# Finer waits at the feed-forward entry and the output tail, with unused semaphores and a callback removed

A Trainium2 kernel in raw Bass, reviewed for correctness before it was run.

## The reference

~~~python
import math
import jax, jax.numpy as jnp
from jax import lax
import numpy as np
D_MODEL = 1024
BATCH = 1
SEQ = 1024
DEPTH = 1
DEC_BATCH = 1
DEC_SEQ = 32
PAST_LEN = 512
CHUNK = 64
N_HEADS = 16
N_KV_HEADS = 4
HEAD_DIM = 64
GROUP = N_HEADS // N_KV_HEADS
ROT_DIM = HEAD_DIM // 4
ROPE_THETA = 500000.0
WINDOW = 128
WIN_CHUNKS = WINDOW // CHUNK
ATTN_SCALE = HEAD_DIM ** -0.5
LRU_WIDTH = D_MODEL
LRU_BLOCKS = 16
LRU_BLOCK_DIM = LRU_WIDTH // LRU_BLOCKS
LRU_C = 8.0
CONV_W = 4
D_FF = -(-8 * D_MODEL // (3 * 256)) * 256
Q_W = N_HEADS * HEAD_DIM
KV_W = N_KV_HEADS * HEAD_DIM
N_IN = Q_W + 2 * KV_W + 2 * LRU_WIDTH + 2 * D_MODEL
IN_SPLITS = (Q_W, Q_W + KV_W, Q_W + 2 * KV_W, Q_W + 2 * KV_W + LRU_WIDTH, Q_W + 2 * KV_W + 2 * LRU_WIDTH)
RMS_EPS = 1e-6
NEG_INF = -1e30
kernel_name = "hybrid_swa_sink_rglru_streaming_step"
def rms_norm(x, g):
    x32 = x.astype(jnp.float32)
    y = x32 * lax.rsqrt(jnp.mean(x32 * x32, axis=-1, keepdims=True) + RMS_EPS)
    return (y * g.astype(jnp.float32)).astype(x.dtype)
def partial_rope(x, positions):
    freqs = ROPE_THETA ** (-jnp.arange(0, ROT_DIM, 2, dtype=jnp.float32) / ROT_DIM)
    ang = positions.astype(jnp.float32)[:, None] * freqs[None, :]
    cos = jnp.cos(ang)[None, :, None, :]
    sin = jnp.sin(ang)[None, :, None, :]
    xr = x[..., :ROT_DIM].astype(jnp.float32)
    x1, x2 = xr[..., : ROT_DIM // 2], xr[..., ROT_DIM // 2:]
    rot = jnp.concatenate([x1 * cos - x2 * sin, x2 * cos + x1 * sin], axis=-1)
    return jnp.concatenate([rot.astype(x.dtype), x[..., ROT_DIM:]], axis=-1)
def sink_attend(q, k, v, mask, sinks):
    s = jnp.einsum('bnqkgd,bnskd->bnkgqs', q, k).astype(jnp.float32) * ATTN_SCALE
    s = jnp.where(mask[None, :, None, None, :, :], s, NEG_INF)
    sink = sinks.astype(jnp.float32).reshape(N_KV_HEADS, GROUP)[:, :, None, None]
    m = jnp.maximum(jnp.max(s, axis=-1, keepdims=True), sink)
    p = jnp.exp(s - m)
    den = jnp.sum(p, axis=-1, keepdims=True) + jnp.exp(sink - m)
    p = (p / den).astype(v.dtype)
    return jnp.einsum('bnkgqs,bnskd->bnqkgd', p, v)
def shift_chunks(xb, j):
    if j == 0:
        return xb
    return jnp.concatenate([jnp.zeros_like(xb[:, :j]), xb[:, :-j]], axis=1)
def banded_window_attention(q, k, v, sinks):
    B, T = q.shape[:2]
    nc = T // CHUNK
    qb = q.reshape(B, nc, CHUNK, N_KV_HEADS, GROUP, HEAD_DIM)
    kb = k.reshape(B, nc, CHUNK, N_KV_HEADS, HEAD_DIM)
    vb = v.reshape(B, nc, CHUNK, N_KV_HEADS, HEAD_DIM)
    shifts = list(range(WIN_CHUNKS - 1, -1, -1))
    kk = jnp.concatenate([shift_chunks(kb, j) for j in shifts], axis=2)
    vv = jnp.concatenate([shift_chunks(vb, j) for j in shifts], axis=2)
    cidx = jnp.arange(nc)
    mask = jnp.concatenate(
        [jnp.broadcast_to((cidx >= j)[:, None, None], (nc, CHUNK, CHUNK)) for j in shifts], axis=-1)
    o = sink_attend(qb, kk, vv, mask, sinks)
    return o.reshape(B, T, N_HEADS, HEAD_DIM)
def cached_window_attention(q, k, v, k_cache, v_cache, sinks, positions):
    B, T = q.shape[:2]
    kk = jnp.concatenate([k_cache.astype(k.dtype), k], axis=1)
    vv = jnp.concatenate([v_cache.astype(v.dtype), v], axis=1)
    kpos = PAST_LEN - WINDOW + jnp.arange(WINDOW + T)
    qc = positions // CHUNK
    kc = kpos // CHUNK
    mask = (kc[None, :] > qc[:, None] - WIN_CHUNKS) & (kc[None, :] <= qc[:, None])
    o = sink_attend(q.reshape(B, 1, T, N_KV_HEADS, GROUP, HEAD_DIM), kk[:, None], vv[:, None], mask[None], sinks)
    return o.reshape(B, T, N_HEADS, HEAD_DIM), kk[:, -WINDOW:], vv[:, -WINDOW:]
def lin_combine(left, right):
    a1, b1 = left
    a2, b2 = right
    return a1 * a2, a2 * b1 + b2
def rg_lru(xc, h0, w_rg, b_rg, w_ig, b_ig, lru_lambda, stream_start):
    B, T, _ = xc.shape
    xb = xc.reshape(B, T, LRU_BLOCKS, LRU_BLOCK_DIM)
    r = jax.nn.sigmoid((jnp.einsum('btnd,nde->btne', xb, w_rg).reshape(B, T, LRU_WIDTH) + b_rg).astype(jnp.float32))
    i = jax.nn.sigmoid((jnp.einsum('btnd,nde->btne', xb, w_ig).reshape(B, T, LRU_WIDTH) + b_ig).astype(jnp.float32))
    log_a = -LRU_C * r * jax.nn.softplus(-lru_lambda.astype(jnp.float32))
    a = jnp.exp(log_a)
    mult = jnp.sqrt(-jnp.expm1(2.0 * log_a))
    if stream_start:
        mult = mult.at[:, 0].set(1.0)
    b = mult * i * xc.astype(jnp.float32)
    b = b.at[:, 0].add(a[:, 0] * h0.astype(jnp.float32))
    _, h = lax.associative_scan(lin_combine, (a, b), axis=1)
    return h.astype(xc.dtype), h[:, -1].astype(xc.dtype)
def trunk_layer(x, positions, k_cache, v_cache, conv_state, h0, stream_start,
                attn_norm, w_in, q_norm, k_norm, sinks, conv_w, conv_b, w_rg, b_rg, w_ig, b_ig,
                lru_lambda, w_attn_out, w_lru_out, w_o, ffn_norm, w_gate_up, w_down):
    B, T, _ = x.shape
    xn = rms_norm(x, attn_norm)
    z = xn @ w_in
    q, k, v, xl, yg, gl = jnp.split(z, IN_SPLITS, axis=-1)
    q = partial_rope(rms_norm(q.reshape(B, T, N_HEADS, HEAD_DIM), q_norm), positions)
    k = partial_rope(rms_norm(k.reshape(B, T, N_KV_HEADS, HEAD_DIM), k_norm), positions)
    v = v.reshape(B, T, N_KV_HEADS, HEAD_DIM)
    if k_cache is None:
        o = banded_window_attention(q, k, v, sinks)
        k_buf, v_buf = k[:, -WINDOW:], v[:, -WINDOW:]
    else:
        o, k_buf, v_buf = cached_window_attention(q, k, v, k_cache, v_cache, sinks, positions)
    attn_branch = o.reshape(B, T, Q_W) @ w_attn_out
    xp = jnp.concatenate([conv_state.astype(xl.dtype), xl], axis=1)
    xc = conv_b + xp[:, 0:T] * conv_w[0]
    for j in range(1, CONV_W):
        xc = xc + xp[:, j:j + T] * conv_w[j]
    new_conv = xp[:, -(CONV_W - 1):]
    h, h_last = rg_lru(xc, h0, w_rg, b_rg, w_ig, b_ig, lru_lambda, stream_start)
    lru_branch = (h * jax.nn.gelu(yg)) @ w_lru_out
    g_a, g_b = jnp.split(jax.nn.sigmoid(gl), 2, axis=-1)
    x = x + (g_a * attn_branch + g_b * lru_branch) @ w_o
    gate, up = jnp.split(rms_norm(x, ffn_norm) @ w_gate_up, 2, axis=-1)
    x = x + (jax.nn.silu(gate) * up) @ w_down
    return x, k_buf, v_buf, new_conv, h_last
def setup_inputs(seed: int = 0) -> dict:
    key = jax.random.key(seed)
    ks = jax.random.split(key, 26)
    f32 = jnp.float32
    nrm = lambda k, shape, s: jax.random.normal(k, shape, f32) * s
    u = jax.random.uniform(ks[16], (DEPTH, LRU_WIDTH), f32, minval=0.9, maxval=0.999)
    base = u ** (1.0 / LRU_C)
    lru_lambda = jnp.log(base) - jnp.log1p(-base)
    return {
        "x_prompt": nrm(ks[0], (BATCH, SEQ, D_MODEL), 1.0),
        "x_sample": nrm(ks[1], (DEC_BATCH, DEC_SEQ, D_MODEL), 1.0),
        "cache_k": nrm(ks[2], (DEPTH, DEC_BATCH, WINDOW, N_KV_HEADS, HEAD_DIM), 1.0),
        "cache_v": nrm(ks[3], (DEPTH, DEC_BATCH, WINDOW, N_KV_HEADS, HEAD_DIM), 1.0),
        "state_conv": nrm(ks[4], (DEPTH, DEC_BATCH, CONV_W - 1, LRU_WIDTH), 1.0),
        "state_lru": nrm(ks[5], (DEPTH, DEC_BATCH, LRU_WIDTH), 0.5),
        "attn_norm": 1.0 + nrm(ks[6], (DEPTH, D_MODEL), 0.05),
        "w_in": nrm(ks[7], (DEPTH, D_MODEL, N_IN), D_MODEL ** -0.5),
        "q_norm": 1.0 + nrm(ks[8], (DEPTH, HEAD_DIM), 0.05),
        "k_norm": 1.0 + nrm(ks[9], (DEPTH, HEAD_DIM), 0.05),
        "sinks": nrm(ks[10], (DEPTH, N_HEADS), 0.5),
        "conv_w": nrm(ks[11], (DEPTH, CONV_W, LRU_WIDTH), CONV_W ** -0.5),
        "conv_b": nrm(ks[12], (DEPTH, LRU_WIDTH), 0.01),
        "w_rg": nrm(ks[13], (DEPTH, LRU_BLOCKS, LRU_BLOCK_DIM, LRU_BLOCK_DIM), LRU_BLOCK_DIM ** -0.5),
        "b_rg": nrm(ks[14], (DEPTH, LRU_WIDTH), 0.01),
        "w_ig": nrm(ks[15], (DEPTH, LRU_BLOCKS, LRU_BLOCK_DIM, LRU_BLOCK_DIM), LRU_BLOCK_DIM ** -0.5),
        "b_ig": nrm(ks[17], (DEPTH, LRU_WIDTH), 0.01),
        "lru_lambda": lru_lambda,
        "w_attn_out": nrm(ks[18], (DEPTH, Q_W, D_MODEL), Q_W ** -0.5),
        "w_lru_out": nrm(ks[19], (DEPTH, LRU_WIDTH, D_MODEL), LRU_WIDTH ** -0.5),
        "w_o": nrm(ks[20], (DEPTH, D_MODEL, D_MODEL), D_MODEL ** -0.5),
        "ffn_norm": 1.0 + nrm(ks[21], (DEPTH, D_MODEL), 0.05),
        "w_gate_up": nrm(ks[22], (DEPTH, D_MODEL, 2 * D_FF), D_MODEL ** -0.5),
        "w_down": nrm(ks[23], (DEPTH, D_FF, D_MODEL), D_FF ** -0.5),
    }
def reference(x_prompt, x_sample, cache_k, cache_v, state_conv, state_lru,
              attn_norm, w_in, q_norm, k_norm, sinks, conv_w, conv_b, w_rg, b_rg, w_ig, b_ig,
              lru_lambda, w_attn_out, w_lru_out, w_o, ffn_norm, w_gate_up, w_down):
    Bp, Tp, _ = x_prompt.shape
    Bs, Ts, _ = x_sample.shape
    pos_p = jnp.arange(Tp)
    pos_s = PAST_LEN + jnp.arange(Ts)
    conv0 = jnp.zeros((Bp, CONV_W - 1, LRU_WIDTH), x_prompt.dtype)
    h0 = jnp.zeros((Bp, LRU_WIDTH), x_prompt.dtype)
    xp, xs = x_prompt, x_sample
    kp_l, vp_l, cp_l, hp_l = [], [], [], []
    ks_l, vs_l, cs_l, hs_l = [], [], [], []
    for l in range(DEPTH):
        w = (attn_norm[l], w_in[l], q_norm[l], k_norm[l], sinks[l], conv_w[l], conv_b[l], w_rg[l], b_rg[l],
             w_ig[l], b_ig[l], lru_lambda[l], w_attn_out[l], w_lru_out[l], w_o[l], ffn_norm[l],
             w_gate_up[l], w_down[l])
        xp, kb, vb, cb, hb = trunk_layer(xp, pos_p, None, None, conv0, h0, True, *w)
        kp_l.append(kb); vp_l.append(vb); cp_l.append(cb); hp_l.append(hb)
        xs, kb, vb, cb, hb = trunk_layer(xs, pos_s, cache_k[l], cache_v[l], state_conv[l], state_lru[l], False, *w)
        ks_l.append(kb); vs_l.append(vb); cs_l.append(cb); hs_l.append(hb)
    return (xp, xs,
            jnp.stack(kp_l), jnp.stack(vp_l), jnp.stack(cp_l), jnp.stack(hp_l),
            jnp.stack(ks_l), jnp.stack(vs_l), jnp.stack(cs_l), jnp.stack(hs_l))
_drawn_inputs = setup_inputs
def setup_inputs(seed=0):
    import zlib
    import numpy as np
    out = dict(_drawn_inputs(seed))
    spreads = {}
    factors = {'q_norm': 8.0, 'sinks': 64.0, 'b_rg': 23.002, 'b_ig': 8.0}
    for name, (base, spread) in spreads.items():
        noise = np.random.default_rng([zlib.crc32(name.encode()), seed]).standard_normal(out[name].shape)
        drawn = base * np.exp(spread * noise) if base else spread * noise
        out[name] = __import__('jax').numpy.asarray(drawn.astype(out[name].dtype))
    for name, factor in factors.items():
        out[name] = (out[name] * factor).astype(out[name].dtype)
    return out
~~~

## The kernel before

This version passed the check below.

Parts that the change does not touch are left out, as marked.

~~~python
import math
from contextlib import ExitStack
import numpy as np
import concourse.bass as bass
from concourse import mybir
D = 1024
SEQ, DEC = 1024, 32
T = SEQ + DEC
PAST = 512
CHUNK, WINDOW, HD, KVH = 64, 128, 64, 4
ROT, THETA = HD // 4, 500000.0
FF = 2816
EPS = 1e-6
P = 128
KC = D // P
NB = 3
BW = T // NB
CONV = 4
XPW = T + 2 * (CONV - 1)
SX0, SX1 = SEQ + CONV - 1, SEQ + 2 * (CONV - 1)
GROUPS = KVH
FFI = FF // P // 2
UW = 1024
KV_CACHED = CHUNK
KW = SEQ + KV_CACHED + DEC
AU = SEQ // CHUNK + 1
ASLOTS = AU + 3
SIDE_MM = 4 * 3 * KC * NB
START_MM, SLOT_MM = 72, 11
RING_A = 4
(V_G1, V_G2, V_W0, V_W1, V_W2, V_W3, V_CB, V_BR, V_BI, V_LAM, V_S0, V_S1, V_S2, V_H0, V_SP, V_NSP) = range(16)
NV_IN, NV = 14, 16
C_ID, C_ONE, C_BLK, C_PERM, C_VEC = 0, P, 2 * P, 3 * P, 4 * P
C_GAIN = C_VEC + KC * NV_IN
C_SINK = C_GAIN + 2
C_END = C_SINK + D // P
HT = 32
# ... lines 38 to 41 left out
class Count:
# ... lines 43 to 49 left out
    def leave(self, trips):
        assert self.at == self.entry - self.per * self.first + self.per, "the loop's body advances by `per`"
        self.at, self.reg = self.entry + self.per * trips, None
    def value(self, plus=0):
        return self.at + plus if self.reg is None else self.reg * self.per + (self.at + plus)
class Job:
    def __init__(self, bank, before, after, unit, done):
        self.bank, self.before, self.after, self.unit, self.done = bank, before, after, unit, done
class Plan:
# ... lines 59 to 88 left out
L_FRONT = 6
N_UNITS = GROUPS * (L_FRONT + 2) + 2 + 2 + 2 + KC + (GROUPS - 1) * 6 + 4 + KC + FFI * 6
W_O_PAIR = (N_UNITS - FFI * 6 - KC) // 2
JOBS_L = 4 * NB + 4 * NB + KC * NB
JOBS_A = KC * NB + 2 * NB + 2 * NB
KVG_DMAS = 16 * 7
JOBS_F = 2 * (4 * NB + KC * NB)
def build(nc, small_in, x_in, cs_in, w_in, kc_in, vc_in, y_out, kp_out, vp_out, ks_out, vs_out, tail_out):
    f32, f32r = mybir.dt.float32, mybir.dt.float32r
    ALU, ACT, AX = mybir.AluOpType, mybir.ActivationFunctionType, mybir.AxisListType
    kt_dram = nc.dram_tensor("kt_scratch", [KVH * HD, KW], f32, kind="Internal").ap()
    v_dram = nc.dram_tensor("v_scratch", [T, KVH * HD], f32, kind="Internal").ap()
    mb_dram = nc.dram_tensor("mb_scratch", [KC, P, T], f32, kind="Internal").ap()
    ta_dram = nc.dram_tensor("ta_scratch", [KC, P, T], f32, kind="Internal").ap()
# ... lines 103 to 105 left out
    with ctx:
        def tensor(stack, name, shape, dt=f32):
            return stack.enter_context(nc.sbuf_tensor(name, shape, dt))
        def sem(name):
            return ctx.enter_context(nc.semaphore(name))
# ... lines 111 to 176 left out
        bank = [ctx.enter_context(nc.psum_tensor(f"bank{i}", [P, 512], f32)) for i in range(8)]
        aux0, aux1 = bank[6], bank[7]
        sbank = bank[RING_A:RING_A + 2]
        small_in_s, x_in_s = sem("small_loaded"), [sem(f"x_loaded{n}") for n in range(NB)]
        x_half_s = sem("x_loaded0_second_half")
        raw_loaded = [sem(f"weights_loaded{i}") for i in range(2)]
        split_done, unit_done, job_done = sem("weights_split"), sem("unit_done"), sem("job_done")
        free = [sem(f"bank_free{i}") for i in range(6)]
        vec_done, sp_act = sem("vectors_done"), sem("softplus_exp")
        xsq_done, xss_done, xstd_done, xrec_done = sem("x_squared"), sem("x_sumsq"), sem("x_std"), sem("x_rstd")
        x32_done, xh_done, xl_done, xlp_done = sem("x_normed"), sem("x_high"), sem("x_low"), sem("x_low_pool")
        zero_done, lru_zero_done = sem("sums_zeroed"), sem("lru_sums_zeroed")
        vg_done, pad_done, conv_done, tail_done = sem("lru_vectors"), sem("conv_pads"), sem("conv_taps"), sem("tails")
        xch_done, xcl_done, a_done, tau_done = sem("conv_high"), sem("conv_low"), sem("lru_a"), sem("lru_tau")
        ix_done, aa_done, msq_done, mult_done = sem("lru_gated_x"), sem("lru_a_squared"), sem("lru_mult_squared"), sem("lru_mult")
        one_done, b_done, h_done, prod_done = sem("lru_first_mult"), sem("lru_b"), sem("lru_h"), sem("lru_product")
        ph_done, pl_done = sem("product_high"), sem("product_low")
        v_stored, kv_stored, cs_loaded = [sem(f"v_stored{i}") for i in range(2)], sem("kv_stored"), sem("rope_loaded")
        ss_done, rot_done, std_done = sem("qk_sumsq"), sem("qk_rotated"), sem("qk_std")
        rot_used, t1_done, rsum_done, rrec_done, rh_done, rope_done = (
            sem("rope_sin"), sem("rope_cos"), sem("rope_sum"), sem("qk_rstd"), sem("rope_head0"), sem("rope_done"))
        k_stored = [sem(f"k_stored{i}") for i in range(2)]
        gb_done, mb_stored = sem("lru_gated"), [sem(f"mb_stored{i}") for i in range(2)]
        kvg_loaded, kz_done = sem("kv_group_loaded"), sem("key_zeros")
        snk_done = sem("sinks_done")
        s_done, t_done, o_done = sem("scores_done"), sem("probs_transposed"), sem("attended")
        mx_done, nm0_done, nm_done = sem("row_max"), sem("neg_max"), sem("sink_less_max")
        exp_done, den_done, rc_done, p_done = sem("exp_done"), sem("denominator"), sem("denominator_inverse"), sem("probs_done")
        pt_done, o32_done, oh_done, ol_done = sem("probs_t_copied"), sem("o_copied"), sem("o_high"), sem("o_low")
        ta_stored = [sem(f"ta_stored{i}") for i in range(NB)]
        mg_loaded = [sem(f"merge_loaded{i}") for i in range(5)]
        mg1_done, mg2_done, mh_done, ml_done = sem("merge_a"), sem("merged"), sem("merged_high"), sem("merged_low")
        xr_loaded = [sem(f"x_again{n}") for n in range(NB)]
        x1_done, n2h_done, x1sq_done, n2l_done, ssum_done = sem("x1_done"), sem("n2_high"), sem("x1_squared"), sem("n2_low"), sem("x1_sumsq")
        ssall_done, std2_done, rstd2_done = sem("x1_sumsq_all"), sem("x1_std"), sem("x1_rstd")
        gate_done, silu_done, up_done, h32_done, hh_done, hl_done = (
            sem("gate_scaled"), sem("silu_done"), sem("up_scaled"), sem("hidden"), sem("hidden_high"), sem("hidden_low"))
        y_done, stored = sem("y_done"), sem("outputs_stored")
        block = ctx.enter_context(nc.Block())
        def wait(eng, s, value):
            if isinstance(value, int):
                if value > 0:
                    eng.wait_ge(s, value)
            else:
                v = eng.to_reg(value) if eng is nc.gpsimd else eng.snap(value)
                eng.wait_ge(small_in_s, 16)
                eng.wait_ge(s, v)
        @block.gpsimd
        def _(pool):
            def split(i, u, first):
                wait(pool, raw_loaded[u], 16 * i + 16)
                if not first:
                    wait(pool, unit_done, 2 * i + u - 1)
                for half in range(2):
                    c = slice(half * UW // 2, (half + 1) * UW // 2)
                    nc.gpsimd.tensor_scalar(wh[:, u, c], wraw[:, u, c], 1.0, 0.0, ALU.mult, ALU.add).then_inc(split_done, 1)
                    wait(pool, split_done, 8 * i + 4 * u + 2 * half + 1)
                    nc.gpsimd.tensor_tensor(wl[:, u, c], wraw[:, u, c], wh[:, u, c].bitcast(f32), ALU.subtract)\
                        .then_inc(split_done, 1)
            for u in range(2):
                split(0, u, True)
            for i in range(KC * NB):
                c, n = i % KC, i // KC
                if c % 4:
                    pool.wait_ge(xh_done, i + 1)
                    nc.gpsimd.tensor_tensor(actl[:, c, blk(n)], x32[:, c % 4, :], acth[:, c, blk(n)].bitcast(f32),
                                            ALU.subtract).then_inc(xlp_done, 1)
            def zero(half):
                nc.gpsimd.memset(acc[:, 4 * half:4 * half + 4, :], 0.0).then_inc(lru_zero_done, 1)
            split(1, 0, False)
            zero(0)
# ... lines 248 to 258 left out
            for m in range(KC):
                if m in (3, 6):
                    split(W_O_PAIR, m // 3 - 1, False)
                merge_low(m)
            with pool.Fori(W_O_PAIR + 1, N_UNITS // 2) as i:
                for u in range(2):
                    split(i, u, False)
        @block.tensor
        def _(pe):
            plan = Plan(job_done, unit_done)
            def mm(*args, **kw):
                return nc.tensor.matmul(*args, **kw)
            def weights(ahead=0, half=0):
                wait(pe, split_done, 4 * plan.units.value(ahead) + 2 * half + 2)
            def products(out, lhs, rhs, cols, first, last):
                mm(out, lhs[0], rhs[0][cols], start=first, stop=False)
                mm(out, lhs[0], rhs[1][cols], start=False, stop=False)
                return mm(out, lhs[1], rhs[0][cols], start=False, stop=last)
            def dense_block(slot, n, rh, rl, each=None, ahead=0):
                job = plan.take(last=n == NB - 1)
                wait(pe, free[job.bank], job.before)
                out = bank[job.bank][:, 0:BW]
                for k in range(KC):
                    if n == 0 and k % 4 == 0:
                        weights(ahead, k // 4)
                    w = slice(k * P, (k + 1) * P)
                    for lhs, rhs in ((wh, rh), (wh, rl), (wl, rh)):
                        i = mm(out, lhs[:, slot, w], rhs[:, k, blk(n)], start=k == 0 and rhs is rh and lhs is wh,
                               stop=k == KC - 1 and lhs is wl)
                        if k == KC - 1 and lhs is wl:
                            i.then_inc(job.done[0], 1)
                        if each:
                            each()
                return job
            def dense(slot, rh, rl, each=None):
                for n in range(NB):
                    dense_block(slot, n, rh, rl, each)
            def down(rh, rl, after_first=None):
                for half in range(2):
                    for ml in range(4):
                        if ml % 2 == 0:
                            weights(0, ml // 2)
                        for n in range(NB):
                            job = plan.take(last=ml == 3 and n == NB - 1)
                            wait(pe, free[job.bank], job.before)
                            out = bank[job.bank][:, 0:BW]
                            for k in range(2):
                                w = slice((2 * ml + k) * P, (2 * ml + k + 1) * P)
                                mm(out, wh[:, half, w], rh[:, k, blk(n)], start=k == 0, stop=False)
                                mm(out, wh[:, half, w], rl[:, k, blk(n)], start=False, stop=False)
                                i3 = mm(out, wl[:, half, w], rh[:, k, blk(n)], start=False, stop=k == 1)
                            i3.then_inc(job.done[0], 1)
                        if half == 0 and ml == 0 and after_first:
                            after_first()
            pe.wait_ge(small_in_s, 16)
            def sumsq(n):
                if n == 2:
                    pe.wait_ge(xstd_done, 1)
                for c in range(KC):
                    if c % 4 == 0:
                        pe.wait_ge(xsq_done, 2 * n + c // 4 + 1)
                    i = mm((aux0, aux1)[n % 2][:, 0:BW], ones, xsq[:, n, c, :], start=c == 0, stop=c == KC - 1)
                i.then_inc(xss_done, 1)
            sumsq(0)
            sumsq(1)
            def lru_front(g, first):
                if first:
                    for n in range(NB):
                        pe.wait_ge(xl_done, KC // 4 * (n + 1))
                        pe.wait_ge(xlp_done, 3 * KC // 4 * (n + 1))
                        for i in range(2):
                            dense_block(i, n, acth, actl, ahead=i)
                            if n == 0 and i == 0:
                                sumsq(2)
                else:
                    for i in range(2):
                        dense(i, acth, actl)
                for i in range(2):
                    dense(0, acth, actl)
                    weights()
                    wait(pe, xcl_done, 2 * g + i + 1)
                    for gate in range(2):
                        for n in range(NB):
                            job = plan.take(last=gate == 1 and n == NB - 1)
                            wait(pe, free[job.bank], job.before)
                            out, w = bank[job.bank][:, 0:BW], slice(gate * P, (gate + 1) * P)
                            mm(out, wh[:, 1, w], xch[:, i, blk(n)], start=True, stop=False)
# ... lines 346 to 356 left out
            for t in range(9):
                if t == 8:
                    plan.units.add()
                job = plan.take(last=t == 8)
                wait(pe, free[job.bank], job.before)
                out, c0 = bank[job.bank][:, 0:KVH * HD], min(t * P, T - P)
                for k in range(KC):
# ... lines 364 to 373 left out
            def qk_aux(base, k, b, after):
                wait(pe, free[b], after)
                wait(pe, std_done, base + k)
                mm(aux0[:, 0:BW], blkones, qsq[:, k % 2, :], start=True, stop=True).then_inc(ss_done, 1)
                wait(pe, rot_used, base + k)
                mm(aux1[:, 0:BW], perm, qsb[:, k % 2, :], start=True, stop=True).then_inc(rot_done, 1)
            def qk(base, late=None, attended=None):
                for i in range(2):
                    for n in range(NB):
# ... lines 383 to 396 left out
            def attention_step(g, i):
# ... lines 398 to 425 left out
                if 0 <= i - 2 < AU:
# ... lines 427 to 430 left out
                    x.then_inc(t_done, 1)
            def down_blocks(slot, rh, rl, each):
                for n in range(NB):
                    for m in range(KC):
                        if n == 0 and m % 2 == 0:
                            weights(m // 4, m % 4 // 2)
                        job = side_down(plan, n * KC + m)
                        wait(pe, free[job.bank], job.before)
                        out = bank[job.bank][:, 0:BW]
                        for k in range(2):
# ... lines 441 to 450 left out
            def group(g, first, last):
                done = [0, 0]
                b = (plan.bank - 1) % RING_A
                late = (6 * g + 6, 5, b, plan.uses[b].value())
                def each():
                    done[0] += 1
                    if done[0] == 9 and not first:
                        qk_aux(*late)
                    if done[1] < ASLOTS and done[0] == step_mm(done[1]):
                        if done[1] == 0:
                            wait(pe, rope_done, 6 * g + 12)
                            wait(pe, kvg_loaded, KVG_DMAS * (g + 1))
                            wait(pe, kz_done, 2)
# ... lines 464 to 480 left out
            for b in (RING_A, RING_A + 1):
                pe.wait_ge(free[b], plan.uses[b].value())
            plan.ring(RING_A)
            group(0, True, False)
# ... lines 485 to 490 left out
            units = plan.units.value() - 2
            for slot, chunks in ((0, range(0, 6)), (1, range(0, 6)), (0, range(6, KC)), (1, range(6, KC))):
                for k in chunks:
                    pe.wait_ge(split_done, 4 * (units + slot) + 2 * (k // 4) + 2)
                    pe.wait_ge(ml_done, k + 1)
                    w = slice(k * P, (k + 1) * P)
                    for n in range(NB):
                        job = jobs[slot * NB + n]
                        if k == 0:
                            pe.wait_ge(free[job.bank], job.before)
                        out = bank[job.bank][:, 0:BW]
                        mm(out, wh[:, slot, w], acth[:, k, blk(n)], start=k == 0, stop=False)
                        mm(out, wh[:, slot, w], actl[:, k, blk(n)], start=False, stop=False)
                        i3 = mm(out, wl[:, slot, w], acth[:, k, blk(n)], start=False, stop=k == KC - 1)
                        if k == KC - 1:
                            i3.then_inc(job.done[0], 1)
            with pe.Fori(1, KC // 2) as i:
                plan.loop(i, 1, 2 * NB, 2)
                for slot in range(2):
                    dense(slot, acth, actl)
            plan.end(KC // 2 - 1)
            def sumsq2():
                for n in range(NB):
                    if n == 2:
                        pe.wait_ge(std2_done, 1)
                    mm((aux0, aux1)[n % 2][:, 0:BW], ones, ssum[:, blk(n)], start=True, stop=True).then_inc(ssall_done, 1)
            def ffn_front(first):
                for i in range(4):
                    dense(i % 2, n2h, n2l)
                    if first and i == 0:
                        pe.wait_ge(ssum_done, KC * NB)
                        sumsq2()
            def ffn_down(i, slot):
                wait(pe, hl_done, 6 * i + 6)
                down(hh[:, slot], hl[:, slot])
            pe.wait_ge(n2l_done, KC * NB)
            ffn_front(True)
            with pe.Fori(0, FFI // 2) as j:
                plan.loop(j, 0, JOBS_F, 12)
                for s in range(2):
                    ffn_front(False)
                    ffn_down(2 * j + s, s)
            plan.end(FFI // 2)
            ffn_down(FFI - 1, 0)
            assert plan.units.value() == N_UNITS
        @block.scalar
        def _(act):
            plan = Plan(job_done, unit_done)
            f = nc.scalar.activation
            act.dma_start(kt_dram[:, SEQ:SEQ + KV_CACHED], kc_in[:, WINDOW - KV_CACHED:WINDOW]).then_inc(kv_stored, 16)
            act.dma_start(ks_out[:, 0:WINDOW - DEC], kc_in[:, DEC:WINDOW]).then_inc(kv_stored, 16)
            act.dma_start(vs_out[0:WINDOW - DEC, :], vc_in[DEC:WINDOW, :]).then_inc(kv_stored, 16)
            act.wait_ge(small_in_s, 16)
            f(spt[:, 0, :], vec_in[:, :, V_LAM], ACT.Abs).then_inc(sp_act, 1)
            act.wait_ge(sp_act, 1)
            f(spt[:, 1, :], spt[:, 0, :], ACT.Exp, scale=-1.0).then_inc(sp_act, 1)
            def squares(n):
                act.wait_ge(x_in_s[n], 16)
                for half in range(2):
                    if n == 0 and half == 1:
                        act.wait_ge(x_half_s, 16)
                    cs4 = slice(4 * half, 4 * half + 4)
                    f(xsq[:, n, cs4, :], acc[:, cs4, blk(n)], ACT.Square).then_inc(xsq_done, 1)
            def root(n):
                act.wait_ge(xss_done, n + 1)
# ... lines 556 to 623 left out
            def lru_products(g):
                for i in range(2):
                    wait(act, prod_done, 2 * g + i + 1)
                    if i == 0:
                        wait(act, unit_done, plan.units.value())
                    f(ph[:, i, :], gel[:, i, :], ACT.Copy).then_inc(ph_done, 1)
            def skip_down():
# ... lines 631 to 640 left out
            def store_v(t):
# ... lines 642 to 644 left out
                else:
                    act.dma_start(v_dram[SEQ:T, :], vst[P - DEC:P, t % 2, :]).then_inc(v_stored[0], 16)
                    act.dma_start(vs_out[WINDOW - DEC:WINDOW, :], vst[P - DEC:P, 0, :]).then_inc(stored, 16)
                if t == 7:
                    act.dma_start(vp_out[:, :], vst[:, 1, :]).then_inc(stored, 16)
            vjobs = []
            for t in range(9):
# ... lines 652 to 663 left out
            act.wait_ge(tail_done, 6 * GROUPS)
            act.dma_start(tail_out, tail[:, :, :]).then_inc(stored, 16)
            act.wait_ge(unit_done, plan.units.value())
            act.wait_ge(v_stored[0], 16 * 5)
            act.wait_ge(v_stored[1], 16 * 4)
            act.wait_ge(stored, 16 * 3)
            act.dma_start(cs[:, :, :], cs_in).then_inc(cs_loaded, 16)
            def qk_copy(base, k, gain):
                job = plan.take(last=k % NB == NB - 1)
                wait(act, *job.done)
                wait(act, rot_done, base + k - 1)
                wait(act, t1_done, base + k - 1)
                f(qsq[:, k % 2, :], bank[job.bank][:, 0:BW], ACT.Square)
                f(qsb[:, k % 2, :], bank[job.bank][:, 0:BW], ACT.Identity, scale=gain).then_inc(free[job.bank], 1)
            def qk_root(base, k):
                wait(act, ss_done, base + k + 1)
                wait(act, rope_done, base + k - 1)
                f(qstd[:, k % 2, :], aux0[:, 0:BW], ACT.Sqrt, scale=1.0 / HD, bias=EPS).then_inc(std_done, 1)
            def store_k(k):
                act.wait_ge(rope_done, k + 1)
                n, slot, rows = k % NB, k % 2, slice(k // NB * P, (k // NB + 1) * P)
                if n < NB - 1:
                    act.dma_start(kt_dram[rows, blk(n)], kst[:, slot, :]).then_inc(k_stored[slot], 16)
                else:
                    a = SEQ - n * BW
                    act.dma_start(kt_dram[rows, n * BW:SEQ], kst[:, slot, 0:a]).then_inc(k_stored[slot], 16)
                    act.dma_start(kt_dram[rows, SEQ + KV_CACHED:KW], kst[:, slot, a:BW]).then_inc(k_stored[slot], 16)
                    act.dma_start(kp_out[rows, :], kst[:, slot, a - WINDOW:a]).then_inc(k_stored[slot], 16)
                    act.dma_start(ks_out[rows, WINDOW - DEC:WINDOW], kst[:, slot, a:BW]).then_inc(k_stored[slot], 16)
            qgain, kgain = small[:, C_GAIN:C_GAIN + 1], small[:, C_GAIN + 1:C_GAIN + 2]
            for k in range(6):
# ... lines 695 to 719 left out
            def store_mb(m):
                act.wait_ge(gb_done, NB * (m + 1))
                act.dma_start(mb_dram[m], acc[:, m, :]).then_inc(mb_stored[m // 4], 16)
            def gate_b(m, n):
                job = plan.take(last=n == NB - 1)
# ... lines 725 to 763 left out
            def group(g, first, last):
# ... lines 765 to 796 left out
                for i in range(ASLOTS + 2):
# ... lines 798 to 800 left out
                    if last and i == 1:
                        act.wait_ge(rope_done, 6 * GROUPS + 6)
                        for half in range(2):
                            act.wait_ge(mb_stored[half], 16 * KC // 2)
                        for n in range(NB):
                            act.wait_ge(ta_stored[n], 32 * g)
# ... lines 807 to 842 left out
            def x1_parts(m, s, more):
                for n in range(NB):
# ... lines 845 to 848 left out
                    f(n2h[:, m, blk(n)], acc[:, m, blk(n)], ACT.Identity, scale=vt[:, m, V_G2:V_G2 + 1])\
                        .then_inc(n2h_done, 1)
                    f(x1sq[:, (s + n) % 2, :], acc[:, m, blk(n)], ACT.Square).then_inc(x1sq_done, 1)
            with act.Fori(0, KC // 2 - 1) as i:
                plan.loop(i, 0, 2 * NB, 2)
# ... lines 854 to 858 left out
            for n in range(NB):
                act.wait_ge(ssall_done, n + 1)
                f(ssum[:, blk(n)], (aux0, aux1)[n % 2][:, 0:BW], ACT.Sqrt, scale=1.0 / D, bias=EPS).then_inc(std2_done, 1)
            def ffn_front(i, slot):
                for c in range(2):
                    for n in range(NB):
                        job = plan.take(last=n == NB - 1)
                        wait(act, free[job.bank], job.after)
                        f(sg[:, n, :], sg[:, n, :], ACT.Silu).then_inc(silu_done, 1)
                    for n in range(NB):
                        plan.take(last=n == NB - 1)
                        wait(act, h32_done, 6 * i + NB * c + n + 1)
                        f(hh[:, slot, c, blk(n)], tu[:, (c + n) % 2, :], ACT.Copy).then_inc(hh_done, 1)
            ffn_front(0, 0)
            with act.Fori(0, FFI // 2) as j:
# ... lines 874 to 880 left out
        def _(dve):
            plan = Plan(job_done, unit_done)
            V = nc.vector
# ... lines 884 to 926 left out
            def skip(jobs, per_unit=NB):
                for n in range(jobs):
                    plan.take(last=n % per_unit == per_unit - 1)
            def add_down(half, ms=range(4)):
                for ml in ms:
                    for n in range(NB):
# ... lines 933 to 1025 left out
            def rope(base, k):
                x = blk(k % NB)
                wait(dve, rot_done, base + k + 1)
                wait(dve, rope_done, base + k)
                V.tensor_tensor(rt2[:, :], aux1[:, 0:BW], cs[:, 1, x], ALU.mult).then_inc(rot_used, 1)
                V.tensor_tensor(rt1[:, :], qsb[:, k % 2, :], cs[:, 0, x], ALU.mult).then_inc(t1_done, 1)
                wait(dve, rot_used, base + k + 1)
                wait(dve, t1_done, base + k + 1)
                V.tensor_tensor(rt1[:, :], rt1[:, :], rt2[:, :], ALU.add).then_inc(rsum_done, 1)
                wait(dve, std_done, base + k + 1)
                V.reciprocal(qstd[:, k % 2, :], qstd[:, k % 2, :]).then_inc(rrec_done, 1)
                wait(dve, rsum_done, base + k + 1)
                wait(dve, rrec_done, base + k + 1)
            def rope_k(k):
                rope(0, k)
                if k >= 2:
                    dve.wait_ge(k_stored[k % 2], 16 * {2: 1, 3: 1, 4: 5, 5: 2}[k])
                V.tensor_tensor(kst[:, k % 2, :], rt1[:, :], qstd[:, k % 2, :], ALU.mult).then_inc(rope_done, 1)
            def rope_q(base, k):
                rope(base, k)
                n = k % NB
                dst = qt[:, 2 * n * BW:2 * (n + 1) * BW].rearrange("p (b i t) -> p b i t", i=2, t=HT)
                V.tensor_tensor(dst[:, :, k // NB, :], rt1[:, :].rearrange("p (b t) -> p b t", t=HT),
                                qstd[:, k % 2, :].rearrange("p (b t) -> p b t", t=HT), ALU.mult).then_inc(rope_done, 1)
            dve.wait_ge(cs_loaded, 16)
            V.memset(kg[HD:P, 0, :], 0.0).then_inc(kz_done, 1)
# ... lines 1052 to 1057 left out
            def gated(m, n):
                job = plan.take(last=n == NB - 1)
                dve.wait_ge(free[job.bank], job.after)
                stt(acc[:, m, blk(n)], tg[:, n, :], 1.0, acc[:, m, blk(n)], ALU.add, ALU.mult).then_inc(gb_done, 1)
            for m in range(KC - 2):
                for n in range(NB):
# ... lines 1064 to 1109 left out
            def group(g, first, last):
# ... lines 1111 to 1125 left out
                if first:
                    for half in range(2):
                        dve.wait_ge(mb_stored[half], 16 * 4)
                        V.memset(acc[:, 4 * half:4 * half + 4, :], 0.0).then_inc(zero_done, 1)
                    dve.wait_ge(zero_done, 2)
                if not last:
# ... lines 1132 to 1147 left out
            for m in range(KC):
# ... lines 1149 to 1152 left out
                dve.wait_ge(mg_loaded[m % 5], 32 * (m // 5 + 1))
                stt(mg[:, m % 5, 0, :], mg[:, m % 5, 0, :], 1.0, acc[:, m, :], ALU.add, ALU.mult).then_inc(mg1_done, 1)
                dve.wait_ge(mg1_done, m + 1)
                V.tensor_tensor(mg[:, m % 5, 0, :], mg[:, m % 5, 0, :], mg[:, m % 5, 1, :], ALU.add).then_inc(mg2_done, 1)
            dve.wait_ge(zero_done, 3)
            def x1_low(m, n, s):
                wait(dve, n2h_done, NB * m + n + 1)
                stt(n2l[:, m, blk(n)], acc[:, m, blk(n)], vt[:, m, V_G2:V_G2 + 1], n2h[:, m, blk(n)].bitcast(f32),
                    ALU.mult, ALU.subtract).then_inc(n2l_done, 1)
                wait(dve, x1sq_done, NB * m + n + 1)
                V.tensor_tensor(ssum[:, blk(n)], ssum[:, blk(n)], x1sq[:, (s + n) % 2, :], ALU.add).then_inc(ssum_done, 1)
            with dve.Fori(0, KC // 2) as i:
                plan.loop(i, 0, 2 * NB, 2)
# ... lines 1166 to 1177 left out
            for n in range(NB):
                dve.wait_ge(std2_done, n + 1)
                V.reciprocal(ssum[:, blk(n)], ssum[:, blk(n)]).then_inc(rstd2_done, 1)
            def ffn_front(i, slot):
                for c in range(2):
                    b0 = 6 * i + NB * c
                    for n in range(NB):
                        job = plan.take(last=n == NB - 1)
                        wait(dve, *job.done)
                        wait(dve, h32_done, b0 + n - 2)
                        wait(dve, rstd2_done, n + 1)
                        V.tensor_tensor(sg[:, n, :], bank[job.bank][:, 0:BW], ssum[:, blk(n)], ALU.mult)\
                            .then_inc(free[job.bank], 1)
                    def low(n):
                        wait(dve, hh_done, b0 + n + 1)
                        V.tensor_tensor(hl[:, slot, c, blk(n)], tu[:, (c + n) % 2, :],
                                        hh[:, slot, c, blk(n)].bitcast(f32), ALU.subtract).then_inc(hl_done, 1)
                    for n in range(NB):
                        job = plan.take(last=n == NB - 1)
                        b = (c + n) % 2
                        wait(dve, *job.done)
                        wait(dve, hl_done, b0 + n - 1)
                        V.tensor_tensor(tu[:, b, :], bank[job.bank][:, 0:BW], ssum[:, blk(n)], ALU.mult)\
                            .then_inc(free[job.bank], 1)
                        wait(dve, free[job.bank], job.after)
                        wait(dve, silu_done, b0 + n + 1)
                        V.tensor_tensor(tu[:, b, :], tu[:, b, :], sg[:, n, :], ALU.mult).then_inc(h32_done, 1)
                        if n >= 1:
                            low(n - 1)
                    low(NB - 1)
            ffn_front(0, 0)
            with dve.Fori(0, FFI // 2) as j:
                plan.loop(j, 0, JOBS_F, 12)
                for s in range(2):
                    ffn_front(2 * j + 1 + s, 1 - s)
                    add_down(0)
                    add_down(1)
            plan.end(FFI // 2)
            for m in range(KC):
                start = plan.bank
                add_down(m // 4, [m % 4])
                last = (start + NB - 1) % 6
                final_jobs.append((last, plan.uses[last].value()))
        @block.sync
        def _(sp):
            sp.dma_start(small[:, :], small_in).then_inc(small_in_s, 16)
            for half in range(2):
                c4 = slice(4 * half, 4 * half + 4)
                sp.dma_start(acc[:, c4, blk(0)], x_in[:, c4, blk(0)]).then_inc((x_in_s[0], x_half_s)[half], 16)
            for u in range(2):
                sp.dma_start(wraw[:, u, :], w_in[u]).then_inc(raw_loaded[u], 16)
            for n in range(1, NB):
                sp.dma_start(acc[:, :, blk(n)], x_in[:, :, blk(n)]).then_inc(x_in_s[n], 16)
            with sp.Fori(1, N_UNITS // 2) as i:
                for u in range(2):
                    wait(sp, split_done, 8 * i + 4 * u - 4)
                    sp.dma_start(wraw[:, u, :], w_in[2 * i + u]).then_inc(raw_loaded[u], 16)
            for m in range(KC):
                b, uses = final_jobs[m]
                sp.wait_ge(free[b], uses)
                sp.dma_start(y_out[m], acc[:, m, :]).then_inc(stored, 16)
            sp.wait_ge(stored, 16 * (KC + 3))
            for i in range(2):
                sp.wait_ge(k_stored[i], 16 * 6)
                sp.wait_ge(mb_stored[i], 16 * 4)
                sp.wait_ge(v_stored[i], 16 * (5 - i))
            for n in range(NB):
                sp.wait_ge(ta_stored[n], 16 * KC)
            sp.wait_ge(kv_stored, 16 * 3)
def weight_units(w):
    w_in, wao, wlo, wo = w["w_in"][0], w["w_attn_out"][0], w["w_lru_out"][0], w["w_o"][0]
    wgu, wd, wr, wi = w["w_gate_up"][0], w["w_down"][0], w["w_rg"][0], w["w_ig"][0]
    q0, k0, v0, x0, y0, a0 = 0, D, D + KVH * HD, D + 2 * KVH * HD, 2 * D + 2 * KVH * HD, 3 * D + 2 * KVH * HD
    b0 = a0 + D
    def cols(m, c0):
        return m[:, c0:c0 + P].reshape(KC, P, P).transpose(1, 0, 2).reshape(P, UW)
    def rows(m, pair):
        part = m[pair * 2 * P:(pair + 1) * 2 * P].reshape(2, P, 2, 4, P)
        return [part[:, :, h].transpose(1, 2, 0, 3).reshape(P, UW) for h in range(2)]
    def gates(c):
# ... lines 1258 to 1266 left out
    def queries(g):
        return [cols(w_in, q0 + (2 * g + i) * P) for i in range(2)]
    def hidden(i):
        return [cols(wgu, h * FF + (2 * i + c) * P) for c in range(2) for h in range(2)]
    units = front(0)
# ... lines 1272 to 1293 left out
def rope_tables():
# ... lines 1295 to 1298 left out
    cos[:ROT], sin[:ROT] = np.tile(np.cos(ang), (2, 1)), np.tile(np.sin(ang), (2, 1))
    return np.stack([np.tile(cos, (2, 1)), np.tile(sin, (2, 1))], 1)
# ... lines 1301 to 1309 left out
def kernel(**inputs):
# ... lines 1311 to 1316 left out
    sinks = np.tile(np.repeat(a["sinks"][0].reshape(GROUPS, 2, 2).transpose(1, 0, 2).reshape(2, 8), HT, 0), (2, 1))
    gains = np.stack([np.tile(a["q_norm"][0], 2), np.tile(a["k_norm"][0], 2)], 1)
# ... lines 1319 to 1330 left out
    args = [nc.dram_tensor(f"in_{k}", v.shape, mybir.dt.float32, kind="ExternalInput").ap() for k, v in arrays.items()]
    args += [nc.dram_tensor(f"out_{k}", s, mybir.dt.float32, kind="ExternalOutput").ap() for k, s in outs.items()]
# ... lines 1333 to 1342 left out
~~~

## The change

The change shortens two serial points of the kernel. The TensorEngine enters the first feed-forward unit as soon as the slices it needs exist, by waiting on `n2l_done` per block and chunk instead of once for all 24 slices. At the end, the last output chunk is stored in three column blocks, each as soon as its own bank has been added into `acc`, and `final_jobs` now records all three banks of every chunk. Five semaphores and the `after_first` callback, taken to be unused, are removed, and an assert pins the parity behind `W_O_PAIR`.

~~~diff
--- before.py
+++ after.py
@@ -192,10 +192,10 @@
         one_done, b_done, h_done, prod_done = sem("lru_first_mult"), sem("lru_b"), sem("lru_h"), sem("lru_product")
         ph_done, pl_done = sem("product_high"), sem("product_low")
         v_stored, kv_stored, cs_loaded = [sem(f"v_stored{i}") for i in range(2)], sem("kv_stored"), sem("rope_loaded")
         ss_done, rot_done, std_done = sem("qk_sumsq"), sem("qk_rotated"), sem("qk_std")
-        rot_used, t1_done, rsum_done, rrec_done, rh_done, rope_done = (
-            sem("rope_sin"), sem("rope_cos"), sem("rope_sum"), sem("qk_rstd"), sem("rope_head0"), sem("rope_done"))
+        rot_used, t1_done, rsum_done, rrec_done, rope_done = (
+            sem("rope_sin"), sem("rope_cos"), sem("rope_sum"), sem("qk_rstd"), sem("rope_done"))
         k_stored = [sem(f"k_stored{i}") for i in range(2)]
         gb_done, mb_stored = sem("lru_gated"), [sem(f"mb_stored{i}") for i in range(2)]
         kvg_loaded, kz_done = sem("kv_group_loaded"), sem("key_zeros")
         snk_done = sem("sinks_done")
@@ -206,13 +206,13 @@
         ta_stored = [sem(f"ta_stored{i}") for i in range(NB)]
         mg_loaded = [sem(f"merge_loaded{i}") for i in range(5)]
         mg1_done, mg2_done, mh_done, ml_done = sem("merge_a"), sem("merged"), sem("merged_high"), sem("merged_low")
         xr_loaded = [sem(f"x_again{n}") for n in range(NB)]
-        x1_done, n2h_done, x1sq_done, n2l_done, ssum_done = sem("x1_done"), sem("n2_high"), sem("x1_squared"), sem("n2_low"), sem("x1_sumsq")
+        n2h_done, x1sq_done, n2l_done, ssum_done = sem("n2_high"), sem("x1_squared"), sem("n2_low"), sem("x1_sumsq")
         ssall_done, std2_done, rstd2_done = sem("x1_sumsq_all"), sem("x1_std"), sem("x1_rstd")
-        gate_done, silu_done, up_done, h32_done, hh_done, hl_done = (
-            sem("gate_scaled"), sem("silu_done"), sem("up_scaled"), sem("hidden"), sem("hidden_high"), sem("hidden_low"))
-        y_done, stored = sem("y_done"), sem("outputs_stored")
+        silu_done, h32_done, hh_done, hl_done = (
+            sem("silu_done"), sem("hidden"), sem("hidden_high"), sem("hidden_low"))
+        stored = sem("outputs_stored")
         block = ctx.enter_context(nc.Block())
         def wait(eng, s, value):
             if isinstance(value, int):
                 if value > 0:
@@ -273,15 +273,17 @@
             def products(out, lhs, rhs, cols, first, last):
                 mm(out, lhs[0], rhs[0][cols], start=first, stop=False)
                 mm(out, lhs[0], rhs[1][cols], start=False, stop=False)
                 return mm(out, lhs[1], rhs[0][cols], start=False, stop=last)
-            def dense_block(slot, n, rh, rl, each=None, ahead=0):
+            def dense_block(slot, n, rh, rl, each=None, ahead=0, before=None):
                 job = plan.take(last=n == NB - 1)
                 wait(pe, free[job.bank], job.before)
                 out = bank[job.bank][:, 0:BW]
                 for k in range(KC):
                     if n == 0 and k % 4 == 0:
                         weights(ahead, k // 4)
+                    if before:
+                        before(n, k)
                     w = slice(k * P, (k + 1) * P)
                     for lhs, rhs in ((wh, rh), (wh, rl), (wl, rh)):
                         i = mm(out, lhs[:, slot, w], rhs[:, k, blk(n)], start=k == 0 and rhs is rh and lhs is wh,
                                stop=k == KC - 1 and lhs is wl)
@@ -292,9 +294,9 @@
                 return job
             def dense(slot, rh, rl, each=None):
                 for n in range(NB):
                     dense_block(slot, n, rh, rl, each)
-            def down(rh, rl, after_first=None):
+            def down(rh, rl):
                 for half in range(2):
                     for ml in range(4):
                         if ml % 2 == 0:
                             weights(0, ml // 2)
@@ -307,10 +309,8 @@
                                 mm(out, wh[:, half, w], rh[:, k, blk(n)], start=k == 0, stop=False)
                                 mm(out, wh[:, half, w], rl[:, k, blk(n)], start=False, stop=False)
                                 i3 = mm(out, wl[:, half, w], rh[:, k, blk(n)], start=False, stop=k == 1)
                             i3.then_inc(job.done[0], 1)
-                        if half == 0 and ml == 0 and after_first:
-                            after_first()
             pe.wait_ge(small_in_s, 16)
             def sumsq(n):
                 if n == 2:
                     pe.wait_ge(xstd_done, 1)
@@ -513,27 +513,29 @@
                 for n in range(NB):
                     if n == 2:
                         pe.wait_ge(std2_done, 1)
                     mm((aux0, aux1)[n % 2][:, 0:BW], ones, ssum[:, blk(n)], start=True, stop=True).then_inc(ssall_done, 1)
+            def x1_ready(n, k):
+                pe.wait_ge(n2l_done, NB * k + n + 1)
             def ffn_front(first):
                 for i in range(4):
-                    dense(i % 2, n2h, n2l)
+                    for n in range(NB):
+                        dense_block(i % 2, n, n2h, n2l, before=x1_ready if first and i == 0 else None)
                     if first and i == 0:
                         pe.wait_ge(ssum_done, KC * NB)
                         sumsq2()
             def ffn_down(i, slot):
                 wait(pe, hl_done, 6 * i + 6)
                 down(hh[:, slot], hl[:, slot])
-            pe.wait_ge(n2l_done, KC * NB)
             ffn_front(True)
             with pe.Fori(0, FFI // 2) as j:
                 plan.loop(j, 0, JOBS_F, 12)
                 for s in range(2):
                     ffn_front(False)
                     ffn_down(2 * j + s, s)
             plan.end(FFI // 2)
             ffn_down(FFI - 1, 0)
-            assert plan.units.value() == N_UNITS
+            assert plan.units.value() == N_UNITS and (N_UNITS - FFI * 6 - KC) % 2 == 0
         @block.scalar
         def _(act):
             plan = Plan(job_done, unit_done)
             f = nc.scalar.activation
@@ -1213,12 +1215,11 @@
                     add_down(0)
                     add_down(1)
             plan.end(FFI // 2)
             for m in range(KC):
-                start = plan.bank
+                first_bank = plan.bank
                 add_down(m // 4, [m % 4])
-                last = (start + NB - 1) % 6
-                final_jobs.append((last, plan.uses[last].value()))
+                final_jobs.append([(b, plan.uses[b].value()) for b in range(first_bank, first_bank + NB)])
         @block.sync
         def _(sp):
             sp.dma_start(small[:, :], small_in).then_inc(small_in_s, 16)
             for half in range(2):
@@ -1232,12 +1233,15 @@
                 for u in range(2):
                     wait(sp, split_done, 8 * i + 4 * u - 4)
                     sp.dma_start(wraw[:, u, :], w_in[2 * i + u]).then_inc(raw_loaded[u], 16)
             for m in range(KC):
-                b, uses = final_jobs[m]
-                sp.wait_ge(free[b], uses)
-                sp.dma_start(y_out[m], acc[:, m, :]).then_inc(stored, 16)
-            sp.wait_ge(stored, 16 * (KC + 3))
+                for n in range(NB):
+                    sp.wait_ge(free[final_jobs[m][n][0]], final_jobs[m][n][1])
+                    if m == KC - 1:
+                        sp.dma_start(y_out[m, :, blk(n)], acc[:, m, blk(n)]).then_inc(stored, 16)
+                if m < KC - 1:
+                    sp.dma_start(y_out[m], acc[:, m, :]).then_inc(stored, 16)
+            sp.wait_ge(stored, 16 * (KC - 1 + NB + 3))
             for i in range(2):
                 sp.wait_ge(k_stored[i], 16 * 6)
                 sp.wait_ge(mb_stored[i], 16 * 4)
                 sp.wait_ge(v_stored[i], 16 * (5 - i))
~~~

## The check

The check is the build for the chip, then a run in the instruction-level simulator with its race detector on. The run must end, and the outputs must be finite and agree with the reference within bounds. The ways it can end:

A. it passes
B. a data race: two accesses to the same memory (SBUF, PSUM or DRAM) that nothing orders, a PSUM bank conflict among them
C. a semaphore race: a wait that different increments can meet, or an increment or clear that is not ordered with a wait and can change what the wait sees
D. deadlock or hang: instructions wait on each other for ever, whether the build finds the cycle, the simulator stops, or the run times out
E. NaN or inf turns up in an output or on the way
F. wrong values: finite, but they differ from the reference by more than the check allows
G. a read of memory that was never written or still holds another tile's data, or an access out of bounds
H. the build refuses the kernel: no space, an operand or instruction that the hardware rules do not allow, or a check of the builder such as low-precision accumulation
I. the chip stops the program with an error

## The review, before the run

**Feed-forward entry: `n2h`, `n2l`.** ACT writes `n2h` and increments `n2h_done`. DVE's `x1_low` waits `n2h_done, NB * m + n + 1`, writes `n2l` and increments `n2l_done`. The value passed to that wait implies chunk-major order, n inside m. So `n2l_done >= NB * k + n + 1` means slice (k, n) of `n2l`, and through DVE's wait the same slice of `n2h`, is written.

`x1_ready(n, k)` waits for exactly that before the three matmuls that read `[:, k, blk(n)]`. For n=0 the values are 1, 4, …, 22; for n=2 they end at 24 = `KC * NB`. One engine increments the semaphore in order, so no other increment can meet the wait. Units i=1..3 carry no callback, but PE issues in order and unit 0 has already covered all 24 slices.

**What else the removed full wait protected.**
- PSUM banks: `wait(pe, free[job.bank], job.before)` still guards every job.
- `aux0`/`aux1`: `sumsq2` still follows `pe.wait_ge(ssum_done, KC * NB)`, and its third block still waits on `std2_done`.
- Weights: the `weights(ahead, k // 4)` waits are unchanged.

**Deadlock.** PE may now stall inside an open accumulation group. By then it has issued every `w_o` job. DVE and ACT need only those jobs and each other to reach `n2l_done` = 24, so there is no cycle.

**Loop trips.** `ffn_front(False)` calls `dense_block` with `before=None`, which is the old `dense`. Job and unit counts in the Fori are unchanged: `JOBS_F` = 2·(12+24) = 72 and 12 units.

**Output tail.** DVE writes `acc[:, m, blk(n)]` and SP reads it after waiting on `free[b]` at that bank's use count. For m<7 SP now waits on all three banks, which is at least as strong as before. For m=7 each DMA reads only the block whose bank it waited for, while DVE writes other columns. `y_out[m, :, blk(n)]` and `acc[:, m, blk(n)]` are both [128, 352], and the three blocks cover T=1056.

**`stored` count.** There are 3 earlier stores on ACT, 7 whole chunks and 3 blocks, so 13 DMAs. The wait is `16 * (KC - 1 + NB + 3)` = 208. The Trainium skill's page "DMA: Bandwidth & Descriptors" says only the full 16 per DMA means the data has landed. This waits for the full total.

**`final_jobs` indices: the least trusted place.** The old line wrapped with `% 6`; the new one uses `range(first_bank, first_bank + NB)` unwrapped. It needs `plan.bank` to be 0 or 3 at the tail.

After the attention phase the ring returns to 6 banks. From there come 24 `down(oh, ol)` jobs, 24 `w_o` jobs, 12 front jobs and 5·72 loop jobs, all multiples of 6. The tail therefore starts on the bank at which that ring began. If `plan.ring` restarts at bank 0, the starts alternate 0, 3 and every index is below 6.

If it kept the position instead, the count runs as follows. 192+9+6+18+6 = 231 jobs leave bank 3, and 120 jobs in the ring of 4 leave bank 3 again. The tail would then start on 3 and 0, and every index would still be below 6. `ring` is not shown. Restarting at 0 is the natural form, since a kept position of 4 or 5 would be invalid in a ring of 4.

**Removed names.** `rh_done`, `x1_done`, `gate_done`, `up_done`, `y_done` and `after_first` have no use in the visible code. A use in a left-out part would stop the build. The visible stages synchronise through `free`, `h32_done` and `rope_done`, so these look like leftovers.

**Assert.** FFI=11 and N_UNITS=142, so 142−66−8 = 68, which is even. It holds.

**Numerics.** The order of every sum is unchanged.

Chances: A 84%, B 3%, C 1%, D 2%, E 0.5%, F 1%, G 1%, H 7%, I 0.5%.

Forecast: A

## The result

The version passed the check.

## Which parts matter

Each of these was run through the same check:

- the change without its part at lines 196 to 197 (from `rot_used, t1_done, rsum_done, rrec_done, rh_done, rope_done = (`) of the kernel before: passed the check
- the change without its part at lines 1217 to 1239 (from `start = plan.bank`) of the kernel before: passed the check

## Why

**Per-slice entry to the feed-forward part.** The old code held PE at `pe.wait_ge(n2l_done, KC * NB)`. The new `x1_ready(n, k)` waits for `NB * k + n + 1` before the three matmuls that read `[:, k, blk(n)]`. That is right only if DVE fills `n2l` chunk by chunk, with the column block innermost.

The code points that way. `x1_low` waits `n2h_done, NB * m + n + 1`, the DVE loop takes `2 * NB` jobs per trip (two chunks), and PE produces those jobs, after a peeled first pair that finishes in the same order, as `for slot in range(2)` around `dense`, which runs over n. The same wait covers `n2h`, because DVE increments `n2l_done` only after its own wait for ACT's slice.

A slip here would be the reader's own loop order, `KC * n + k + 1`. For n=0, k=7 it asks for 8, while slice (7, 0) is the 22nd to be finished, so PE could read unfinished `n2h` and `n2l` (not run).

**Later blocks of the same unit.** Block n=2 ends at 3·7+2+1 = 24, the old total. PE issues in order, so i=1..3 and every `ffn_front(False)` are covered without a callback.

**No cycle.** When PE stops inside an open accumulation group it has already issued every `w_o` job that the missing slices need. The group's bank was granted by `wait(pe, free[job.bank], job.before)`. `sumsq2` writes `aux0` and `aux1`, banks 6 and 7, outside the ring, and keeps its wait on `ssum_done`.

**Banks at the tail.** `range(first_bank, first_bank + NB)` does not wrap, while `free` has six entries. The chunks start alternately at s and s+3 modulo 6. Starts of 1 and 4, or 2 and 5, would both reach index 6 or more. Of the three pairs, only 0 and 3 stays in range, and since the build ran, those are the starts. Between the start of the six-bank ring and the tail, an odd number of three-job stages more or fewer outside the loops would still keep these indices in range; a number of jobs not divisible by three would not (not run).

**Use counts.** After chunk m is added, each of its three banks has had its latest use in that chunk, so `plan.uses[b].value()` names that use. The next use of the same bank is two chunks later.

**Split store of the last chunk.** SP waits for the bank of block n, then reads only `acc[:, m, blk(n)]`. DVE may still be writing the other blocks, which are disjoint columns of 352. Moving the DMA in front of its wait would race with DVE's add (not run).

**The final total.** ACT makes three stores on `stored`; SP makes seven whole chunks and three blocks. That is 13 DMAs, 208, and `16 * (KC - 1 + NB + 3)` is 208. The old `16 * (KC + 3)` is 176, which would be met two DMAs' worth early (not run).

**Removed names.** No code that the build ran refers to them, since the build succeeded. Keeping `rh_done` declared also passed, so its presence is neutral.

**What the runs show.** The kernel with the old tail and old final count passes too, so the tail change is not needed for correctness. No run isolates `x1_ready`; the full version's pass with the race detector supports it. Nothing shown measures whether either change saves time.

## On a chip

Nothing shown ran on a chip, so the gain in time from earlier entry and from the split store is open. The final wait is for the code's full count of 208, at which every increment has arrived. The Trainium skill's DMA page warns that a lower value on a semaphore shared by DMAs in flight does not show which of them has landed, and it advises one semaphore per in-flight slot.

## The review in hindsight

The forecast was right. Two steps decided it: matching `NB * k + n + 1` to the producer's order instead of the reader's, and counting `stored` as 13 DMAs. It also put its least trust in the unwrapped `range(first_bank, first_bank + NB)`, which was the place where a wrong start would have stopped the build.

One step was looser than it had to be. The review took chunk-major order from the value in DVE's `n2h_done` wait alone; that value names a slice but does not fix the order in which slices are visited. The visible `plan.loop(i, 0, 2 * NB, 2)` on DVE and PE's `for slot in range(2)` around `dense` give the order more directly.

The ring's restart at bank 0 was argued as the natural form, since `ring` is left out. It was marked as doubtful and given its share under H, which is fair.

## What to carry to other kernels

When one wait for a total is split into waits per slice, derive each count from the order in which the producer finishes slices, then check that the last one equals the old total. When one store becomes several, recount every DMA on the shared semaphore and wait for the full sum, since a partial count on a semaphore shared by DMAs in flight does not say which of them have landed. When a modulo on a ring index is dropped, list the possible starting positions and check that each stays in range.
